# A change to a kernel

A Trainium2 kernel in raw Bass. Each change is traced through the code before it is run; then its result is given, and at the end why.

## The inputs

From the reference program:

~~~python
D_MODEL = 2048
BATCH = 1
SEQ = 256
DEPTH = 1
DEC_BATCH = 8
DEC_SEQ = 1
PAST_LEN = 2048
PAGE_SIZE = 128
D_MIX = D_MODEL
D_HGRN = D_MIX // 2
HGRN_DK = 128
HGRN_DV = 128
HGRN_HEADS = D_HGRN // HGRN_DV
D_FORGET = HGRN_HEADS * HGRN_DK
D_POOL = D_MIX - D_HGRN
POOL_WINDOWS = (2, 4, 8, 16)
N_POOL = len(POOL_WINDOWS)
D_PG = D_POOL // N_POOL
POOL_BUF = max(POOL_WINDOWS) - 1
D_IN = 2 * D_FORGET + 2 * D_HGRN + D_POOL
D_FF = -(-(8 * D_MODEL) // (3 * 256)) * 256
PLE_DIM = 256
CHUNK = 16
EPS = 1e-6
kernel_name = "hymba_hgrn2_multiscale_pool_decoder"
_drawn_inputs = setup_inputs
def setup_inputs(seed: int = 0) -> dict:
    key = jax.random.key(seed)
    ks = jax.random.split(key, 20)
    f32 = jnp.float32
    def nrm(k, shape, scale):
        return jax.random.normal(k, shape, f32) * scale
    def gain(k, shape):
        return 1.0 + 0.02 * jax.random.normal(k, shape, f32)
    return {
        'x_prompt': nrm(ks[0], (BATCH, SEQ, D_MODEL), 1.0),
        'x_sample': nrm(ks[1], (DEC_BATCH, DEC_SEQ, D_MODEL), 1.0),
        'state_hgrn': nrm(ks[2], (DEPTH, DEC_BATCH, HGRN_HEADS, HGRN_DK, HGRN_DV), 0.5),
        'state_pool': nrm(ks[3], (DEPTH, DEC_BATCH, POOL_BUF, D_POOL), 1.0),
        'p_prompt': nrm(ks[4], (DEPTH, BATCH, SEQ, PLE_DIM), 1.0),
        'p_sample': nrm(ks[5], (DEPTH, DEC_BATCH, DEC_SEQ, PLE_DIM), 1.0),
        'g_mix': gain(ks[6], (DEPTH, D_MODEL)),
        'w_in': nrm(ks[7], (DEPTH, D_MODEL, D_IN), D_MODEL ** -0.5),
        'lb_logits': nrm(ks[8], (DEPTH, D_FORGET), 0.5),
        'g_head': gain(ks[9], (DEPTH, HGRN_DV)),
        'w_pool': nrm(ks[10], (DEPTH, N_POOL, D_PG, D_PG), D_PG ** -0.5),
        'pool_scale': gain(ks[11], (DEPTH, D_POOL)),
        'w_out': nrm(ks[12], (DEPTH, D_MIX, D_MODEL), D_MIX ** -0.5),
        'g_ffn': gain(ks[13], (DEPTH, D_MODEL)),
        'w_gate_up': nrm(ks[14], (DEPTH, D_MODEL, 2 * D_FF), D_MODEL ** -0.5),
        'w_down': nrm(ks[15], (DEPTH, D_FF, D_MODEL), D_FF ** -0.5),
        'w_ple': nrm(ks[16], (DEPTH, PLE_DIM, D_MODEL), PLE_DIM ** -0.5),
        'g_ple': gain(ks[17], (DEPTH, D_MODEL)),
        'w_ple_gate': nrm(ks[18], (DEPTH, D_MODEL, D_MODEL), D_MODEL ** -0.5),
        'g_final': gain(ks[19], (D_MODEL,)),
    }
def setup_inputs(seed=0):
    import zlib
    import numpy as np
    out = dict(_drawn_inputs(seed))
    spreads = {}
    factors = {'g_head': 7.106, 'pool_scale': 5.444, 'g_ffn': 4.746, 'g_ple': 7.438, 'g_final': 2.91}
    for name, (base, spread) in spreads.items():
        noise = np.random.default_rng([zlib.crc32(name.encode()), seed]).standard_normal(out[name].shape)
        drawn = base * np.exp(spread * noise) if base else spread * noise
        out[name] = __import__('jax').numpy.asarray(drawn.astype(out[name].dtype))
    for name, factor in factors.items():
        out[name] = (out[name] * factor).astype(out[name].dtype)
    return out
~~~

## The kernel

This version passes the check below. Parts that the changes do not touch are left out, as marked.

~~~python
from contextlib import ExitStack
import numpy as np
import concourse.bass as bass
from concourse import mybir
ALU = mybir.AluOpType
ACT = mybir.ActivationFunctionType
F32 = mybir.dt.float32
F16 = mybir.dt.float16
U8 = mybir.dt.uint8
P = 128
D = 2048
KT = D // P
SEQ = 256
NSAMP = 8
TOK = SEQ + NSAMP
HEADS = 8
# ... lines 17 to 26 left out
COLS = 512
BLOCK_KT = 2
TPG = COLS // P
RAW_SLOTS = 4
HL_SLOTS = 8
AHEAD = 4
# ... lines 33 to 50 left out
    def __init__(self, prev, groups, bpg, closed=False, vstep=None, after_pad=0, dmas=1,
                 narrow=False, by_block=False, tpg=TPG):
        self.dmas, self.narrow = dmas, narrow
        self.groups, self.bpg, self.closed, self.after_pad = groups, bpg, closed, after_pad
# ... lines 55 to 97 left out
for _ in range(OUT_GROUPS - 1):
# ... lines 99 to 101 left out
for _ in range(OUT_GROUPS):
# ... lines 103 to 106 left out
S_DOWN = Stage(S_FFN, D // 256, FT // 4, vstep=FT // 4 + 1, by_block=True, tpg=2)
S_GATE = Stage(S_DOWN, 4, 8, after_pad=1, narrow=True)
# ... lines 109 to 112 left out
IN_KIND = ("q", "f", "v", "q", "f", "v", "g", "g", "u", "u")
IN_HALF = (0, 0, 0, 1, 1, 1, 0, 1, 0, 1)
IN_GATED = (0, 1, 3, 4, 6, 7)
IN_BLOCKS = S_IN.b_end
# ... lines 117 to 123 left out
X_TURN_AT, X_LOAD_AT, PT_AT, CONST_AT = 42, 16, 16, 8
# ... lines 125 to 146 left out
JOBS = [("xs", "dve"), ("xq", "dve"), ("vec", "dve")]
JOBS += [(f"n1_{k}", "dve") for k in range(KT)]
for _b in range(MIX_END):
    if _b == PT_AT:
        JOBS += [(f"pt_{k}", "dve") for k in range(2)]
    for _c in range(QUADS):
# ... lines 153 to 159 left out
        elif _r == 16:
            JOBS += [(f"cr_{_c}", "dve")]
        elif _r in (18, 19):
            JOBS += [(f"ks_{2 * _c + _r - 18}", "dve")]
        elif _r in (20, 21):
            JOBS += [(f"o_{2 * _c + _r - 20}", "act")]
        elif _r == 22:
            JOBS += [(f"sf_{_c}", "act")]
    for _p in range(PAIRS):
        _r = _b - SAMPLE_AT[_p]
        if _r == 0:
            JOBS += [(f"kv_{_p}", "act")]
        elif _r in (2, 4):
            JOBS += [(f"ou_{_p}_{_r - 2 + j}", "dve") for j in range(2)]
        elif _r == 10:
            JOBS += [(f"os_{_p}", "dve")]
    if _b == BUF_AT:
        JOBS += [("sb", "dve")]
    if _b in U_LAST_AT:
        JOBS += [(f"ut_{U_LAST_AT.index(_b)}", "act")]
    if _b == OSS_AT:
        JOBS += [("oss", "dve")]
    if _b in O_MIX_AT:
# ... lines 183 to 191 stand in the diff
LATE_COLS, LAST_COLS = slice(P, TOK), slice(0, P)
SUMS_BEHIND, LAST_TURNS_BEHIND, JOBS_BEHIND = 30, 8, 6
JOB = {name: n for n, (name, _) in enumerate(JOBS)}
JOB_BANKS = 4
MASKS = P + 2 * (P - 2)
def job_value(name):
    return JOB[name] + 1
def drained_value(n):
    return sum(e == JOBS[n][1] for _, e in JOBS[:n + 1])
def drain_of(name):
    return JOBS[JOB[name]][1], drained_value(JOB[name])
def build(nc, io):
    with ExitStack() as ctx:
        def sb(name, shape, dt=F32):
            return ctx.enter_context(nc.sbuf_tensor(name, shape, dt))
        def sem(name):
            return ctx.enter_context(nc.semaphore(name))
        raw = sb("raw", [P, RAW_SLOTS, BLOCK_KT * COLS])
        hl = sb("hl", [P, 2, HL_SLOTS * BLOCK_KT * COLS], F16)
# ... lines 211 to 214 left out
        big = sb("big", [P, 6 * HEADS * TOK])
        hid = sb("hid", [P, KT * TOK])
        n_hi = nrm[:, 0:KT * TOK // 2].bitcast(F16).rearrange("p (k t) -> p k t", t=TOK)
        n_lo = nrm[:, KT * TOK // 2:].bitcast(F16).rearrange("p (k t) -> p k t", t=TOK)
# ... lines 219 to 223 left out
        h_all = hid[:, :].rearrange("p (k t) -> p k t", t=TOK)
# ... lines 225 to 229 left out
        def part(n):
            return big[:, n * HEADS * TOK:(n + 1) * HEADS * TOK].rearrange("p (h t) -> p h t", t=TOK)
# ... lines 232 to 234 left out
        ff_hi = big[:, 0:FFW].bitcast(F16).rearrange("p (k t) -> p k t", t=TOK)
        ff_lo = big[:, FFW:2 * FFW].bitcast(F16).rearrange("p (k t) -> p k t", t=TOK)
        xn_tok = big[:, 0:2 * D].rearrange("p (a d) -> p a d", a=2)
        ple_tok = big[:, 3 * D:3 * D + 2 * PLE].rearrange("p (a d) -> p a d", a=2)
        ple_smp = big[0:NSAMP, 3 * D + 2 * PLE:3 * D + 3 * PLE]
        vec_rows = big[0:NVEC, 3 * D + 3 * PLE:3 * D + 3 * PLE + P]
        junk = big[:, 4 * D:5 * D]
        masks_f = big[:, 5 * D:5 * D + MASKS]
        spare = xe[:, KT * TOK:]
        comb = spare[:, 0:2 * TOK]
        comb2 = comb.rearrange("p (a t) -> p a t", a=2)
        u2 = spare[:, 2 * TOK:2 * TOK + HALF_T]
# ... lines 247 to 252 stand in the diff
        scores = mix[:, 0:1024].rearrange("p (a h t) -> p a h t", a=2, h=4)
        k_end16 = mix[:, 1536:2560].bitcast(F16).rearrange("p (n h a d) -> p n h a d", n=2, h=4, a=2)
        v16 = mix[:, 2560:3584].bitcast(F16).rearrange("p (n h a v) -> p n h a v", n=2, h=4, a=2)
        sc16 = xe[:, 4160:5696].bitcast(F16).rearrange("p (n a h t) -> p n a h t", n=2, a=3, h=4)
        kv_smp = xe[:, 0:512].bitcast(F16).rearrange("p (s h j d) -> p s h j d", s=2, h=2, j=2)
# ... lines 258 to 280 left out
        ident = sb("ident", [P, P])
# ... lines 282 to 328 left out
        landed = [sem(f"landed{s}") for s in range(RAW_SLOTS)]
        hi_done, lo_done, used = sem("hi_done"), sem("lo_done"), sem("used")
        acc_done, acc_free = sem("acc_done"), sem("acc_free")
        gate_ready = sem("gate_ready")
        job_done = sem("job_done")
        drained = {"act": sem("drained_act"), "dve": sem("drained_dve")}
        x_in = [sem("x_in0"), sem("x_in1"), sem("x_in_smp")]
        id_in, c_in, v_in, p_in, buf_in = sem("id_in"), sem("c_in"), sem("v_in"), sem("p_in"), sem("buf_in")
        state_in = [sem("state_in0"), sem("state_in1")]
        state_out = [sem("state_out0"), sem("state_out1")]
        stored, buf_stored = sem("stored"), sem("buf_stored")
        const_ready, idle_ready, xq_ready, ns_ready = sem("const_ready"), sem("idle_ready"), sem("xq_ready"), sem("ns_ready")
        xs_ready, ns_hi = sem("xs_ready"), sem("ns_hi")
        x_blk_in, masks_ready, x_ready = sem("x_blk_in"), sem("masks_ready"), sem("x_ready")
        sq_ready, mean_ready, rstd_ready, xn_ready = sem("sq_ready"), sem("mean_ready"), sem("rstd_ready"), sem("xn_ready")
        n_hi_ready, n_ready, n_odd = sem("n_hi_ready"), sem("n_ready"), sem("n_odd")
        q16_ready, s_hi_ready, s_lo_ready = sem("q16_ready"), sem("s_hi_ready"), sem("s_lo_ready")
        lev_ready, tot_ready, zero_ready = sem("lev_ready"), sem("tot_ready"), sem("zero_ready")
        tok_hi, sc_ready = sem("tok_hi"), sem("sc_ready")
        sf_out = sem("sf_out")
        pool_ready, pd_hi_ready, pd_ready = sem("pool_ready"), sem("pd_hi_ready"), sem("pd_ready")
        mix_tmp, mix_hi, mix_ready = sem("mix_tmp"), sem("mix_hi"), sem("mix_ready")
        chain = sem("chain")
        esum_ready, hsq_ready, diag_ready = sem("esum_ready"), sem("hsq_ready"), sem("diag_ready")
# ... lines 353 to 358 stand in the diff
        t_ready, sum_ready, p1_ready, up_chain, ff_hi_ready = (
            sem(n) for n in ("t_ready", "sum_ready", "p1_ready", "up_chain", "ff_hi_ready"))
        down_sums, down_p1, h_ready, nh_ready = (sem(n) for n in ("down_sums", "down_p1", "h_ready", "nh_ready"))
        half_done = sem("half_done")
        named = {"used": used, "acc_done": acc_done}
        def ntmp(k):
            return (a32, tg32)[k % 4 // 2][:, k % 2, :]
        def y_bank(eng, name):
            eng.wait_ge(job_done, job_value(name))
            return wrk[:, JOB[name] % JOB_BANKS, :]
        def y_cols(c):
            return slice(Y_GROUPS[c][0] * P, (Y_GROUPS[c][-1] + 1) * P)
        def late_bank(n, cols):
            return n if cols is LATE_COLS else n - LATE_TILES[0]
        def wait_tile(eng, st, i, n, j=0):
            name, value = st.tile_done(i, n, j)
            eng.wait_ge(named[name], value)
        def rows(ap):
            return ap.rearrange("o (k p) n -> p (o k) n", p=P)
# ... lines 378 to 383 stand in the diff
            def load(st, i, j, src, first=False):
                if not first:
                    sp.wait_ge(lo_done, st.block(i, j) - st.raw_before(i, j) + 1)
                s = st.raw_slot(j)
                dst = raw[:, s, :]
                if st.dmas == 2:
                    dst = dst.rearrange("p (k s n) -> p k s n", k=BLOCK_KT, s=2)
                    for half in range(2):
                        sp.dma_start(dst[:, :, half, :], src[:, :, half, :]).then_inc(landed[s], 16)
                    return
                if len(src.shape) == 3:
                    dst = dst.rearrange("p (k n) -> p k n", k=src.shape[1])
                elif len(src.shape) == 4:
                    dst = dst.rearrange("p (g k n) -> p g k n", g=src.shape[1], k=src.shape[2])
                sp.dma_start(dst, src).then_inc(landed[s], 16)
            def std(w):
                return lambda i, j: w[:, 2 * j:2 * j + 2, bass.ds(i * COLS, COLS)]
# ... lines 401 to 404 left out
            sp.dma_start(x_tok[:, 0, :], io["x_prompt"][0, 0:P, :]).then_inc(x_in[0], 16)
            sp.dma_start(x_tok[:, 1, :], io["x_prompt"][0, P:SEQ, :]).then_inc(x_in[1], 16)
# ... lines 407 to 415 left out
            for i, st in enumerate(S_OUT_P):
                for j in range(4):
                    load(st, 0, j, std(w_out)(i, 4 + j))
            for j in range(4):
                load(S_PLE, 0, j, w_ple[:, :, j * COLS:(j + 1) * COLS])
            for j in range(8):
                load(S_FFN0, 0, j, w_gu[:, 2 * j:2 * j + 2, :, 0:256])
            with sp.Fori(0, S_FFN.groups) as i:
                for j in range(8):
                    load(S_FFN, i, j, gate_up(i, j))
            with sp.Fori(0, S_DOWN.groups) as i:
                for j in range(S_DOWN.bpg):
                    load(S_DOWN, i, j, w_down[:, 4 * j:4 * j + 4, bass.ds(i * 256, 256)])
            for j in range(8):
                load(S_GATE, 0, j, std(w_gate)(0, j))
            with sp.Fori(1, S_GATE.groups - 1) as i:
                for j in range(8):
# ... lines 433 to 438 stand in the diff
            sp.wait_ge(drained["act"], drain_of("yp_3_1")[1])
            sp.dma_start(io["y_prompt"][0, P:SEQ, Y_EARLY:], y_tok[:, 1, Y_EARLY:]).then_inc(stored, 16)
            sp.wait_ge(drained["act"], drain_of("yq")[1])
            sp.dma_start(io["y_sample"].rearrange("b o (k d) -> (b o k) d", d=P), y_smp).then_inc(stored, 16)
            for n, cols in enumerate((slice(0, Y_CUT), slice(Y_CUT, Y_LATE))):
                sp.wait_ge(y_scaled, 3 + n)
                sp.dma_start(io["y_prompt"][0, 0:P, cols], y_tok[:, 0, cols]).then_inc(stored, 16)
            sp.wait_ge(stored, 16 * 6)
            sp.wait_ge(buf_stored, 16 * 3)
            sp.wait_ge(sf_out, 16 * QUADS)
            sp.wait_ge(state_out[0], 16 * PAIRS)
            sp.wait_ge(state_out[1], 16 * PAIRS)
        @block.gpsimd
        def _(pool):
# ... lines 453 to 455 left out
            for name, n in VEC_ROWS:
                at = VEC_AT[name][0]
                src = io[name].rearrange("a (k p) -> (a k) p", p=P) if name != "g_final" else \
                    io[name].rearrange("(k p) -> k p", p=P)
                pool.dma_start(vec_rows[at:at + n, :], src).then_inc(v_in, 16)
# ... lines 461 to 465 left out
            pool.wait_ge(drained["dve"], drain_of(f"n1_{KT - 1}")[1])
# ... lines 467 to 472 left out
            def x_blocks(ns):
                for n in ns:
                    m, q = n // 4, n % 4
                    pool.wait_ge(lo_done, X_LOAD_AT + AHEAD + 2 * n // 3)
                    src = io["x_prompt"][0, 32 * m:32 * m + 32, :].rearrange("r (k q f) -> r k q f", q=4, f=32)
                    pool.dma_start(x_blk[32 * q:32 * q + 32, :, 32 * m:32 * m + 32], src[:, :, q, :]).then_inc(x_blk_in, 16)
# ... lines 479 to 484 left out
            for p in range(PAIRS):
                for h in (2 * p, 2 * p + 1):
                    pool.wait_ge(drained["dve"], drain_of(f"ou_{p}_3")[1])
# ... lines 488 to 496 left out
                if p == 1:
                    pool.wait_ge(job_done, job_value("sb"))
# ... lines 499 to 501 left out
            pool.wait_ge(drained["act"], drain_of("ut_1")[1])
            pool.dma_start(io["new_pool_prompt"][0, 0, :, :], u_last[0:POOL_BUF, :]).then_inc(buf_stored, 16)
            pool.dma_start(io["new_pool_sample"][0, :, POOL_BUF - 1, :], u_last[POOL_BUF:, :]).then_inc(buf_stored, 16)
            for k in range(1, KT, 2):
# ... lines 506 to 511 stand in the diff
                act.wait_ge(landed[st.raw_slot(j)], 16 * st.landed(i, j))
                b = st.block(i, j)
                if not (isinstance(b, int) and b < HL_SLOTS):
                    act.wait_ge(used, b - st.hl_before(i, j) + 1)
                nc.scalar.activation(hi[:, st.hl_slot(j, half), :], raw[:, st.raw_slot(j), :], ACT.Copy,
# ... lines 517 to 529 left out
            def group(st, i, evac, nxt=None, between=None, done=AHEAD, late=0):
                for j in range(done, st.bpg):
                    split(st, i, j)
                    if between and j == AHEAD + 1:
                        between()
                if nxt is None:
                    for j in range(AHEAD - late):
                        split(st, i + 1, j)
                else:
                    for j in range(min(AHEAD, nxt.bpg)):
                        split(nxt, 0, j)
                evac()
                for j in range(AHEAD - late, AHEAD):
                    split(st, i + 1, j)
            def wait_job(name):
                act.wait_ge(job_done, job_value(name))
            act.dma_start(ident[:], io["c_ident"]).then_inc(id_in, 16)
# ... lines 547 to 559 left out
            def x_scaled(c):
                cols = slice(c * COLS, (c + 1) * COLS)
                nc.scalar.activation(xn_tok[:, 1, cols], x_tok[:, 1, cols], ACT.Copy, scale=rs10[:, 1:2]).then_inc(xn_act, 1)
            x_scaled(0)
            act.wait_ge(xs_ready, 1)
            nc.scalar.activation(n_hi[:, :, SEQ:TOK], xs_n, ACT.Copy).then_inc(ns_hi, 1)
# ... lines 566 to 579 left out
            def evict_in(i):
# ... lines 581 to 585 left out
                dst = v_all if IN_KIND[i] == "v" else u_all
                for n in range(TPG):
                    wait_tile(act, S_IN, i, n)
                    if IN_KIND[i] == "v":
# ... lines 590 to 592 left out
                        nc.scalar.activation(smp, acc[:, n, SEQ:TOK], ACT.Copy, scale=C_N).then_inc(acc_free, 1)
# ... lines 594 to 596 left out
            def pack_keys(c, l):
                if l == 0:
                    act.wait_ge(acc_free, TPG * (3 * c + 2))
                    if c:
                        wait_job(f"lv_{c - 1}_{LEVELS - 2}")
                        act.wait_ge(drained["act"], drain_of(f"o_{2 * c - 1}")[1])
                else:
                    act.wait_ge(lev_ready, 16 * c + 2 * l + 1)
                    wait_job(f"lv_{c}_{l - 1}")
                k = k_all[:, 4 * c:4 * c + 4, 0:SEQ].rearrange("p h (a n s k) -> p a h n s k", a=2, s=2, k=1 << l)
                to = k_pack.rearrange("p h (n s k) -> p h n s k", s=2, k=1 << l)
# ... lines 608 to 610 left out
            def quad_part(c, r):
                if r in range(0, 14, 2):
                    pack_keys(c, r // 2)
                if r in (9, 11):
                    name = f"vt_{2 * c + (r - 9) // 2}"
                    wait_job(name)
                    nc.scalar.activation(v16[:, 0, r - 9:r - 7], wrk[:, JOB[name] % JOB_BANKS, :]
                                         .rearrange("p (h a v) -> p h a v", h=2, a=2), ACT.Copy, scale=TSCALE).then_inc(tok_hi, 1)
                elif r == 16:
                    wait_job(f"cr_{c}")
                    nc.scalar.activation(sc16[:, 0, 2], wrk[:, JOB[f"cr_{c}"] % JOB_BANKS, :]
                                         .rearrange("p (h t) -> p h t", h=4), ACT.Copy, scale=TSCALE).then_inc(tok_hi, 1)
                elif r == 17:
                    act.wait_ge(drained["dve"], drain_of(f"lv_{c}_{LEVELS - 2}")[1])
                    nc.scalar.activation(sc16[:, 0, 0:2], scores, ACT.Copy, scale=TSCALE).then_inc(tok_hi, 1)
                elif r in (18, 19):
                    name = f"ks_{2 * c + r - 18}"
                    wait_job(name)
                    nc.scalar.activation(k_end16[:, 0, 2 * r - 36:2 * r - 34], wrk[:, JOB[name] % JOB_BANKS, :]
                                         .rearrange("p (h a v) -> p h a v", h=2, a=2), ACT.Copy, scale=TSCALE).then_inc(tok_hi, 1)
                elif r in (20, 21):
                    p = 2 * c + r - 20
                    wait_job(f"o_{p}")
                    if p:
                        act.wait_ge(drained["act"], drain_of(f"o_{p - 1}")[1])
# ... lines 636 to 640 left out
                    nc.scalar.activation(o_tok[:, 2 * p:2 * p + 2], o_ps, ACT.Copy, scale=C_T).then_inc(drained["act"], 1)
# ... lines 642 to 650 left out
            def sample_part(p, r):
                if r == 0:
# ... lines 653 to 655 left out
                    nc.scalar.activation(kv_smp, wrk[:, JOB[f"kv_{p}"] % JOB_BANKS, :].bitcast(F16)
                                         .rearrange("p (s h j d) -> p s h j d", s=2, h=2, j=2), ACT.Copy)\
                        .then_inc(drained["act"], 1)
                elif r in (5, 6):
                    h = 2 * p + r - 5
                    act.wait_ge(drained["dve"], drain_of(f"ou_{p}_3")[1])
                    if p:
                        wait_job(f"os_{p - 1}")
                    nc.scalar.activation(s_hi[h % 2], state[:, h % 2], ACT.Copy).then_inc(s_hi_ready, 1)
# ... lines 665 to 674 left out
            def square_h(i):
                for n in range(TPG):
                    act.wait_ge(acc_free, S_OUT_P[i].tile(0, n) + 1)
                    act.wait_ge(out_chain, i * TPG + (n + 1))
                    nc.scalar.activation(gate_t[:, n, :], h_all[:, i * TPG + n, :], ACT.Square).then_inc(hsq_ready, 1)
            for b in range(MIX_END):
# ... lines 681 to 693 left out
                if b in U_LAST_AT:
                    n = U_LAST_AT.index(b)
                    wait_job(f"ut_{n}")
                    nc.scalar.activation(u_last[:, n * 512:(n + 1) * 512],
                                         wrk[0:POOL_BUF + NSAMP, JOB[f"ut_{n}"] % JOB_BANKS, :], ACT.Copy)\
                        .then_inc(drained["act"], 1)
                if b == PD_HI_AT:
                    act.wait_ge(pool_ready, len(WINDOWS))
                    act.wait_ge(pd_ready, 1)
                    nc.scalar.activation(pd_hi, pd_all, ACT.Copy, scale=NSCALE).then_inc(pd_hi_ready, 1)
# ... lines 704 to 714 left out
            for j in range(4):
# ... lines 716 to 724 left out
                for k in ((), range(0, 2), range(2, 6), range(6, KT))[j]:
# ... lines 726 to 728 left out
                    nc.scalar.activation(n_hi[:, k, :], ntmp(k), ACT.Copy).then_inc(n_hi_ready, 1)
# ... lines 730 to 735 left out
            def ff_high(i):
                act.wait_ge(ffn_chain, i + 1)
                nc.scalar.activation(ff_hi[:, bass.ds(i * 2, 2), :], a32[:], ACT.Copy).then_inc(ff_hi_ready, 1)
            def ffn_group(i, nxt, i_nxt):
# ... lines 740 to 749 left out
                nc.scalar.activation(comb[:, 0:HALF_T], banks[1].p1, ACT.Copy).then_inc(p1_ready, 1)
# ... lines 751 to 753 left out
            def next_high(i):
                act.wait_ge(h_ready, i + 1)
                at = bass.ds(i * 2, 2)
                nc.scalar.activation(n_hi[:, at, :], h_all[:, at, :], ACT.Copy, scale=HSCALE).then_inc(nh_ready, 1)
            def down_group(i, half, nxt, first=False):
# ... lines 759 to 772 left out
                if not first:
                    act.wait_ge(used, S_DOWN.block(i, S_DOWN.bpg - 1) + (1 if nxt is S_DOWN else 0))
                    nc.scalar.activation(comb[:, 0:HALF_T], banks[half].p1, ACT.Copy).then_inc(down_p1, 1)
            down_group(0, 0, S_DOWN, first=True)
            down_group(1, 1, S_DOWN)
            with act.Fori(1, S_DOWN.groups // 2 - 1) as i:
                down_group(i * 2, 0, S_DOWN)
                down_group(i * 2 + 1, 1, S_DOWN)
            down_group(S_DOWN.groups - 2, 0, S_DOWN)
            down_group(S_DOWN.groups - 1, 1, S_GATE)
            act.wait_ge(e_ready, KT)
            group(S_GATE, 0, lambda: gates(S_GATE, 0, range(TPG), C_H), between=lambda: next_high(S_DOWN.groups - 1))
# ... lines 785 to 806 stand in the diff
            nc.scalar.activation(rs[:, 1:3], rs[:, 1:3], ACT.Sqrt).then_inc(rstd_ready, 1)
            late_sigmoid(2, LAST_COLS, 3)
            act.wait_ge(rs_final, 1)
            nc.scalar.activation(y_tok[:, 1, Y_LATE:], y_bank(act, "yp_3_1"), ACT.Copy, scale=rs[:, 1:2])\
                .then_inc(drained["act"], 1)
            nc.scalar.activation(y_smp, y_bank(act, "yq")[:, 0:P], ACT.Copy, scale=rs[:, 2:3]).then_inc(drained["act"], 1)
# ... lines 813 to 816 left out
            nc.scalar.activation(y_tok[:, 0, Y_LATE:], y_bank(act, "yp_3_0"), ACT.Copy, scale=rs[:, 0:1])\
                .then_inc(drained["act"], 1)
            act.wait_ge(drained["act"], drain_of("yp_3_0")[1])
            act.dma_start(io["y_prompt"][0, 0:P, Y_LATE:], y_tok[:, 0, Y_LATE:]).then_inc(stored, 16)
        @block.vector
        def _(dve):
            links = [0]
            stt, ts, tt = nc.vector.scalar_tensor_tensor, nc.vector.tensor_scalar, nc.vector.tensor_tensor
            def link(ins):
                if isinstance(ins, str):
                    dve.wait_ge(drained["dve"], drain_of(ins)[1])
# ... lines 828 to 835 left out
            def group(st, i, evac, nxt=None, between=None, done=AHEAD, late=0):
                later = [(st, i, j) for j in range(done, st.bpg)]
                later += [(st, i + 1, j) for j in range(AHEAD - late)] if nxt is None else \
                    [(nxt, 0, j) for j in range(min(AHEAD, nxt.bpg))]
                for n, s in enumerate(later):
                    split(*s)
                    if between:
                        between(n)
                evac()
                for j in range(AHEAD - late, AHEAD):
                    split(st, i + 1, j)
            def wait_job(name):
                dve.wait_ge(job_done, job_value(name))
# ... lines 849 to 852 left out
            def token_rstd(name, n):
                ts(ss[:, 0:2], bank(name)[:, 0:2], 1.0 / D, EPS, ALU.mult, ALU.add)
                link(drain(ts(ss[0:NSAMP, 2:3], bank(name)[0:NSAMP, 2:3], 1.0 / D, EPS, ALU.mult, ALU.add), name))
# ... lines 856 to 858 left out
            def rstd_row(name, n):
                link(drain(ts(h_sq, bank(name)[:, 0:TOK], 1.0 / D, EPS, ALU.mult, ALU.add), name))
# ... lines 861 to 863 left out
            def drain(ins, name):
                ins.then_inc(drained["dve"], 1)
                return name
# ... lines 867 to 880 left out
            link(drain(nc.vector.tensor_copy(x_s, bank("xs")[:, 0:KT * NSAMP].rearrange("p (k b) -> p k b", b=NSAMP)), "xs"))
# ... lines 882 to 885 left out
            drain(ts(ss10[:, 2:], bank("xq")[:, 0:NSAMP], 1.0 / D, EPS, ALU.mult, ALU.add), "xq")
# ... lines 887 to 889 left out
            dve.wait_ge(drained["dve"], drain_of("xq")[1])
            nc.vector.reciprocal(rs10, ss10).then_inc(mean_ready, 1)
            wait_job("vec")
            drain(nc.vector.tensor_copy(vec[:], bank("vec")[:, 0:NVEC]), "vec")
            dve.wait_ge(drained["dve"], drain_of("vec")[1])
# ... lines 895 to 915 left out
            tt(n_lo[:, :, SEQ:TOK], xs_n, n_hi[:, :, SEQ:TOK], ALU.subtract).then_inc(ns_ready, 1)
            for k in range(KT):
# ... lines 918 to 924 left out
                drain(stt(n_lo[:, k, 0:SEQ], bank(f"n1_{k}")[:, 0:SEQ], gm8[:, k:k + 1], n_hi[:, k, 0:SEQ],
# ... lines 926 to 1006 left out
            def sample_halves(c):
# ... lines 1008 to 1013 left out
                src = [x[:, hs, SEQ:TOK].unsqueeze(3).to_broadcast([P, 4, NSAMP, 2]) for x in (k_all, v_all)]
# ... lines 1015 to 1025 left out
            def take_scores(c, l):
                name = f"lv_{c}_{l}"
                dve.wait_ge(drained["dve"], drain_of(f"lv_{c}_{l - 1}" if l else f"dg_{c}_1")[1])
                src = bank(name).rearrange("p (h a k) -> p a h k", h=4, a=2)
# ... lines 1030 to 1088 left out
            def window(g):
# ... lines 1090 to 1093 left out
                dst = win[0]
# ... lines 1095 to 1097 left out
                while m < w:
                    last, dst = dst, win[n % 2]
# ... lines 1100 to 1148 left out
            for b in range(MIX_END):
# ... lines 1150 to 1224 left out
                if b in range(X_TURN_AT, X_TURN_AT + KT // 2):
                    ks = slice(2 * (b - X_TURN_AT), 2 * (b - X_TURN_AT) + 2)
# ... lines 1227 to 1292 left out
            def token_sums(t, x, f):
                r11, r21, r12, r22 = quarters(x)
                t1, t3, t2, t4 = (t[:, :, k] for k in range(4))
                dst, x, y, op = ((t1, r12, r11, ALU.subtract), (t3, r12, r22, ALU.add), (t2, t1, r22, ALU.add),
# ... lines 1297 to 1392 left out
            def next_low(i):
                dve.wait_ge(nh_ready, i + 1)
                at = bass.ds(i * 2, 2)
                stt(n_lo[:, at, :], h_all[:, at, :], HSCALE, n_hi[:, at, :], ALU.mult, ALU.subtract).then_inc(n_ready, 2)
# ... lines 1397 to 1489 left out
            def gate_tile(i, n, summed=True):
                dve.wait_ge(gate_ready, i * TPG + (SIG_GATE + n + 1))
                h = tile_of(h_all, i, n)
                stt(tg32[:, 0, :], gate_t[:, n, :], one(g_ple, i, n), tile_of(e_all, i, n),
                    ALU.mult, ALU.mult).then_inc(acc_free, 1)
                dve.wait_ge(acc_free, S_GATE.tile(i, n) + 1)
# ... lines 1496 to 1501 left out
            def evac_gate(i):
                for n in range(TPG):
                    gate_tile(i, n)
            at, n = VEC_AT["g_ple"]
            g_ple = vec[:, at:at + n]
            gf = VEC_AT["g_final"][0]
            g_fin = vec[:, gf:gf + KT]
            def gained(i, ns=range(TPG)):
                for n in ns:
# ... lines 1511 to 1524 stand in the diff
                stt(t, gate_t[:, n, cols], one(g_ple, last_gate, n), tile_of(e_all, last_gate, n)[:, cols],
                    ALU.mult, ALU.mult).then_inc(tail_chain, 1)
                dve.wait_ge(tail_chain, at + 1)
                tt(h, h, t, ALU.add).then_inc(tail_chain, 1)
# ... lines 1529 to 1533 left out
            def late_gain(n, toks):
                h = tile_of(h_all, last_gate, n)[:, toks]
                ts(h, h, one(g_fin, last_gate, n), None, ALU.mult).then_inc(hg_part, 1)
            def late_rstd(name, at, n, cols, value):
                v, r = ss[:, cols], rs[:, cols]
                wait_job(name)
                link(drain(ts(v, bank(name)[:, 0:n], 1.0 / D, EPS, ALU.mult, ALU.add), name))
                nc.vector.reciprocal(r, v).then_inc(mean_ready, 1)
                dve.wait_ge(rstd_ready, at)
                newton(r, v, rt[:, 0:n]).then_inc(rs_final, 1)
                dve.wait_ge(rs_final, value)
            def scaled(a, cols):
                ts(y_tok[:, a, cols], y_tok[:, a, cols], rs[:, a:a + 1], None, ALU.mult).then_inc(y_scaled, 1)
# ... lines 1547 to 1561 stand in the diff
            dve.wait_ge(tail_chain, 7)
            both = [x[:, SEQ:TOK].unsqueeze(2).to_broadcast([P, NSAMP, KT]) for x in (h_ssq, h_sq)]
            tt(smp_sums.rearrange("p (b k) -> p b k", k=KT), both[0], both[1], ALU.add).then_inc(tail_chain, 1)
            late_gain(2, slice(P, SEQ))
            dve.wait_ge(tail_chain, 6)
            late_gain(3, slice(P, SEQ))
# ... lines 1568 to 1574 stand in the diff
            late_gain(2, LAST_COLS)
# ... lines 1576 to 1582 stand in the diff
        def _(pe):
            mm = nc.tensor.matmul
            def first_block(small):
                for kk in range(BLOCK_KT):
                    pe.wait_ge(drained["dve"], drain_of(f"n1_{kk}")[1])
                    for n in range(TPG):
                        out, cols = acc[:, n, 0:TOK], slice(kk * COLS + n * P, kk * COLS + (n + 1) * P)
                        mm(out, hi[:, 0, cols], n_hi[:, kk, :], start=kk == 0, stop=False)
                        mm(out, hi[:, 0, cols], n_lo[:, kk, :], start=False, stop=False)
                        last = mm(out, lo[:, 0, cols], n_hi[:, kk, :], start=False, stop=False)
# ... lines 1593 to 1595 left out
                for _ in small:
                    pass
            def stream(st, i, x_hi, x_lo, ready=None, layout=None, sigmoid_frees=False, woven=None, blocks=None):
                for j in range(blocks or st.bpg):
                    pe.wait_ge(lo_done, st.block(i, j) + 1)
                    if ready:
                        ready(j)
                    small = woven(j) if woven else iter(())
                    narrow = st.one_tile(i)
                    if st is S_IN and j == 0 and i == 0:
                        first_block(small)
                        continue
                    for n in (j // 2,) if narrow else range(TPG):
                        if j == 0 or st.closed or (narrow and j % 2 == 0):
                            t = st.tile(i, n, j)
                            if st is S_IN and IN_KIND[i - 1] == "f":
                                pe.wait_ge(gate_ready, TPG * IN_GATED.index(i - 1) + n + 1)
                            elif sigmoid_frees:
                                pe.wait_ge(gate_ready, t - (S_GATE.t0 - SIG_GATE) - (TPG - 1))
                            elif not (isinstance(t, int) and t < TPG):
                                pe.wait_ge(acc_free, t - (TPG - 1))
                        out = acc[:, n, 0:TOK]
                        for kk in range(8 if narrow else BLOCK_KT):
                            at, kt = layout(j, n, kk) if layout else (kk * COLS + n * P, BLOCK_KT * j + kk)
                            if narrow:
                                at, kt = kk * P, 8 * (j % 2) + kk
                            wh = hi[:, st.hl_slot(j), at:at + P]
                            wl = lo[:, st.hl_slot(j), at:at + P]
                            first = kk == 0 and (j == 0 or st.closed)
                            final = kk == BLOCK_KT - 1 and (j == st.bpg - 1 or st.closed)
                            if narrow:
                                first, final = kk == 0 and j % 2 == 0, kk == 7 and j % 2 == 1
                            mm(out, wh, x_hi[:, kt, :], start=first, stop=False)
                            next(small, None)
                            mm(out, wh, x_lo[:, kt, :], start=False, stop=False)
                            next(small, None)
                            last = mm(out, wl, x_hi[:, kt, :], start=False, stop=final)
                            if narrow:
                                if kk == 7:
                                    last.then_inc(used, 1)
                            elif kk == BLOCK_KT - 1:
                                if n == TPG - 1:
                                    last.then_inc(used, 1)
                                elif final:
                                    last.then_inc(acc_done, 1)
                            next(small, None)
                    for _ in small:
                        pass
# ... lines 1644 to 1647 left out
            def job(name):
                n = JOB[name]
                if n >= JOB_BANKS:
                    pe.wait_ge(drained[JOBS[n - JOB_BANKS][1]], drained_value(n - JOB_BANKS))
                return wrk[:, n % JOB_BANKS, :]
# ... lines 1653 to 1663 left out
            last.then_inc(job_done, 1)
# ... lines 1665 to 1667 left out
            mm(job("xq")[:, 0:NSAMP], ones[:], xs_ssq, start=True, stop=True).then_inc(job_done, 1)
            idle_matmuls(IDLE_MMS[2])
            pe.wait_ge(v_in, 16 * len(VEC_ROWS))
            nc.tensor.transpose(job("vec")[:, 0:NVEC], vec_rows, ident[0:NVEC, 0:NVEC]).then_inc(job_done, 1)
# ... lines 1672 to 1676 left out
            def n_features(k):
# ... lines 1678 to 1683 left out
                nc.tensor.transpose(out[:, P:SEQ], xn_tok[:, 1, k * P:(k + 1) * P], ident[:]).then_inc(job_done, 1)
# ... lines 1685 to 1688 left out
            def first_ready(j):
                if j == 0:
                    pe.wait_ge(ns_ready, 1)
                else:
                    pe.wait_ge(drained["dve"], drain_of(f"n1_{2 * j + 1}")[1])
# ... lines 1694 to 1698 left out
            def ple_features():
# ... lines 1700 to 1705 left out
                for k, out in enumerate(outs):
                    nc.tensor.transpose(out[:, SEQ:TOK], ple_smp[:, k * P:(k + 1) * P], ident[0:NSAMP, 0:NSAMP])\
                        .then_inc(job_done, 1)
# ... lines 1709 to 1780 left out
            def pair_out(p):
# ... lines 1782 to 1784 left out
                for h in range(2):
                    hq = 2 * (p % 2) + h
                    for q, parts in enumerate(((0,), (2, 1))):
                        dst = out[:, (2 * h + q) * P:(2 * h + q + 1) * P]
# ... lines 1789 to 1888 left out
            def out_ready(j):
                if j == 0:
                    pe.wait_ge(drained["dve"], drain_of("ot_1")[1])
                    pe.wait_ge(mix_ready, 2)
                if j == 2:
                    pe.wait_ge(drained["dve"], drain_of(f"ot_{PAIRS - 1}")[1])
            for i, st in enumerate(S_OUT_O):
# ... lines 1896 to 1899 left out
                stream(st, 0, m_hi, m_lo, ready=out_ready if i == 0 else None,
                       woven=lambda j: behind(JOBS_BEHIND, in_jobs(IN_BLOCKS + 4 * i + j)))
# ... lines 1902 to 1904 left out
            def token_sums(name, summed, value):
# ... lines 1906 to 1910 left out
                last.then_inc(job_done, 1)
            def sum_h(j):
                if j == 1:
                    token_sums("hs", out_chain, TPG + KT)
                if j == 2:
# ... lines 1916 to 1918 left out
                    mm(out[:, SEQ:TOK], ones[0:NSAMP, :], diag_smp, start=True, stop=True).then_inc(job_done, 1)
# ... lines 1920 to 1975 left out
            mm(out[:, 0:TOK], ones[:], e_ssq, start=True, stop=True).then_inc(job_done, 1)
# ... lines 1977 to 2010 left out
                    down_block(i, half, j, plain, final)
            down_group(0, 0, plain=True)
            down_group(1, 1)
            with pe.Fori(1, S_DOWN.groups // 2 - 1) as i:
                down_group(i * 2, 0)
# ... lines 2016 to 2037 stand in the diff
                for j in (2 * n, 2 * n + 1):
                    pe.wait_ge(lo_done, S_GATE.block(last_gate, j) + 1)
                    for kk in range(8):
                        kt, slot = 8 * (j % 2) + kk, S_GATE.hl_slot(j)
                        wh, wl = hi[:, slot, kk * P:(kk + 1) * P], lo[:, slot, kk * P:(kk + 1) * P]
                        begin = j == 2 * n and kk == 0
                        end = j == 2 * n + 1 and kk == 7
                        mm(out, wh, n_hi[:, kt, cols], start=begin, stop=False)
                        next(small, None)
                        mm(out, wh, n_lo[:, kt, cols], start=False, stop=False)
                        next(small, None)
                        last = mm(out, wl, n_hi[:, kt, cols], start=False, stop=end)
                        if not end:
                            next(small, None)
                last.then_inc(tail_acc, 1)
                for _ in small:
                    pass
            def late_sums():
                out = job("ya")
                pe.wait_ge(tail_chain, 8)
                for src in (h_ssq, h_sq):
                    mm(out[:, 0:1], src[:, P:SEQ], ones[:, 0:1], start=src is h_ssq, stop=src is h_sq)
                mm(out[:, 1:2], smp_sums, ones[:, 0:1], start=True, stop=True).then_inc(job_done, 1)
                yield
                out = job("yp_3_1")
                for n, k in enumerate(range(12, 16)):
                    if k >= 14:
                        pe.wait_ge(hg_part, k - 13)
                    last = nc.tensor.transpose(out[:, n * P:(n + 1) * P], h_all[:, k, P:SEQ], ident[:])
                    if k == 15:
                        last.then_inc(job_done, 1)
                    yield
# ... lines 2070 to 2076 stand in the diff
            def last_turns(ks):
                for k in ks:
                    last = nc.tensor.transpose(turns[:, (k - 12) * P:(k - 11) * P], h_all[:, k, 0:P], ident[:])
                    if k == 15:
                        last.then_inc(job_done, 1)
                    yield
            pe.wait_ge(hg_ready, KT - 2)
            late_pass(3, LAST_COLS, behind(LAST_TURNS_BEHIND, last_turns((12, 13))))
# ... lines 2085 to 2087 left out
            for _ in last_turns((14,)):
                pass
            pe.wait_ge(tail_chain, 15)
            mm(sums[:, 0:1], h_sq[:, LAST_COLS], ones[:, 0:1], start=False, stop=True).then_inc(job_done, 1)
            pe.wait_ge(hg_part, 5)
            for _ in last_turns((15,)):
# ... lines 2094 to 2116 left out
def kernel(**inputs):
# ... lines 2118 to 2122 left out
    for name, a in given.items():
        arrays[f"in_{name}_dram"] = a
        io[name] = nc.dram_tensor(f"in_{name}_dram", a.shape, mybir.dt.from_np(a.dtype), kind="ExternalInput").ap()
    for name, shape in _OUTS:
        io[name] = nc.dram_tensor(f"out_{name}_dram", shape, F32, kind="ExternalOutput").ap()
# ... lines 2128 to 2130 left out
~~~

## The check

Each version is built for the chip and then run in the instruction-level simulator with its race detector on. The run must end, and the outputs must be finite and agree with the reference within bounds. A version can fail by a data race, a semaphore race, a deadlock, NaN or inf, wrong values, a read of memory that it has not written, or a refusal by the build. The simulator fills memory that was never written with NaN and refuses most reads of bytes that still belong to an earlier tile. The race detector takes semaphore waits and drains, with what follows from them, as order. Queue order serves between TensorE's matmuls and transposes, except in the row-tile case below; on another engine it does not order a compute instruction's write after an earlier compute instruction's read, whatever the distance. It also counts as data races, when nothing orders them, two engines on one PSUM bank and 32-partition quadrant, reads included; two matmuls from different row tiles of one tiling mode into one bank and quadrant; and two Pool instructions in which different Q7 cores both read or both write the same 16 partitions, the cores being counted from each operand's start partition. A wait on an engine's compute instruction covers its earlier compute instructions. Most reads of SBUF or PSUM bytes last written under another tensor's name are refused, padding included.

## Change 1, to the kernel above

~~~diff
--- before.py
+++ after.py
@@ -183,9 +183,6 @@
         JOBS += [(f"ot_{O_MIX_AT.index(_b)}", "dve")]
 JOBS += [("hs", "dve"), ("hb", "dve"), ("es", "dve")]
 Y_GROUPS = (range(0, 4), range(4, 8), range(8, 12))
-Y_AT = (1, 3, 5)
-for _c in range(3):
-    JOBS += [(f"yp_{_c}_0", "dve"), (f"yp_{_c}_1", "act")]
 JOBS += [("ya", "dve"), ("yp_3_1", "act"), ("yq", "act"), ("yb", "dve"), ("yp_3_0", "act")]
 Y_LATE, Y_CUT, Y_EARLY = 12 * P, 6 * P, 8 * P
 LATE_TILES = (2, 3)
@@ -247,6 +244,8 @@
         e_sq, e_ssq = (spare[:, 660 + n * TOK:660 + (n + 1) * TOK] for n in range(2))
         x_blk = big[:, 4 * HEADS * TOK:4 * HEADS * TOK + KT * SEQ].rearrange("p (k t) -> p k t", t=SEQ)
         y_tok = big[:, 0:2 * D].rearrange("p (a d) -> p a d", a=2)
+        y_blk = big[:, 5 * D // 2:5 * D // 2 + 12 * SEQ].rearrange("p (c m k f) -> p c m k f", c=3, m=8, f=32)
+        y_rows = nc.dram_tensor("y_rows", (3, 32, 8, COLS), F32, kind="Internal").ap()
         h_smp, y_smp = (big[:, 2 * D + n * P:2 * D + (n + 1) * P] for n in range(2))
         pd_hi = big[:, 0:HEADS * TOK // 2].bitcast(F16).rearrange("p (k t) -> p k t", t=TOK)
         pd_lo = big[:, HEADS * TOK // 2:HEADS * TOK].bitcast(F16).rearrange("p (k t) -> p k t", t=TOK)
@@ -353,6 +352,8 @@
         out_chain, ffn_chain, down_chain, gate_chain = (sem(n) for n in ("out_chain", "ffn_chain", "down_chain", "gate_chain"))
         e_rstd, e_ready, osq_ready, kv4_ready, xn_bc, rs_final = sem("e_rstd"), sem("e_ready"), sem("osq_ready"), sem("kv4_ready"), sem("xn_bc"), sem("rs_final")
         y_scaled = sem("y_scaled")
+        y_turned, y_in = sem("y_turned"), sem("y_in")
+        y_out = [sem(f"y_out{c}") for c in range(3)]
         tail_acc, tail_sig, tail_chain, hg_part = sem("tail_acc"), sem("tail_sig"), sem("tail_chain"), sem("hg_part")
         rs0_ready, xn_act, packed = sem("rs0_ready"), sem("xn_act"), sem("packed")
         ff_ready, hg_ready, xn_o = sem("ff_ready"), sem("hg_ready"), sem("xn_o")
@@ -378,6 +379,16 @@
         w_in, w_out, w_ple, w_down, w_gate = (rows(io[n]) for n in ("w_in", "w_out", "w_ple", "w_down", "w_ple_gate"))
         w_gu = io["w_gate_up"].rearrange("o (k p) (s n) -> p (o k) s n", p=P, s=2)
         w_pool = io["w_pool"].rearrange("o g (k p) n -> p (o g) k n", p=P)
+        def y_turns(queue, c):
+            queue.wait_ge(y_turned, 2 * (c + 1))
+            for q in range(4):
+                dst = y_rows[c].rearrange("r m (k q f) -> q r (m k) f", q=4, f=32)[q]
+                src = y_blk[32 * q:32 * q + 32, c].rearrange("r m k f -> r (m k) f")
+                queue.dma_start(dst, src).then_inc(y_out[c], 16)
+            queue.wait_ge(y_out[c], 16 * 4)
+            for a in range(2):
+                for m in range(4):
+                    queue.dma_start(y_tok[32 * m:32 * m + 32, a, y_cols(c)], y_rows[c, :, 4 * a + m, :]).then_inc(y_in, 16)
         block = ctx.enter_context(nc.Block())
         @block.sync
         def _(sp):
@@ -433,6 +444,7 @@
                     load(S_GATE, i, j, std(w_gate)(i, j))
             for j in range(8):
                 load(S_GATE, S_GATE.groups - 1, j, one_tile(w_gate)(S_GATE.groups - 1, j))
+            y_turns(sp, len(Y_GROUPS) - 1)
             sp.wait_ge(y_scaled, 1)
             sp.dma_start(io["y_prompt"][0, P:SEQ, 0:Y_EARLY], y_tok[:, 1, 0:Y_EARLY]).then_inc(stored, 16)
             sp.wait_ge(y_scaled, 2)
@@ -506,6 +518,8 @@
                 pool.wait_ge(n_hi_ready, KT + k + 1)
                 pool.wait_ge(xn_ready, X_SCALED + k + 1)
                 nc.gpsimd.tensor_tensor(n_lo[:, k, :], ntmp(k), n_hi[:, k, :], ALU.subtract).then_inc(n_odd, 1)
+            for c in range(len(Y_GROUPS) - 1):
+                y_turns(pool, c)
         @block.scalar
         def _(act):
             def split(st, i, j, half=0):
@@ -785,22 +799,16 @@
             with act.Fori(1, S_GATE.groups - 1) as i:
                 group(S_GATE, i, lambda: gates(S_GATE, i, range(TPG), C_H, reuse=True))
             last = S_GATE.groups - 1
-            def y_taken(c):
-                nc.scalar.activation(y_tok[:, 1, y_cols(c)], y_bank(act, f"yp_{c}_1")[:, 0:len(Y_GROUPS[c]) * P], ACT.Copy)\
-                    .then_inc(drained["act"], 1)
             def late_sigmoid(n, cols, value):
                 act.wait_ge(tail_acc, value)
                 src = acc[:, late_bank(n, cols), cols]
                 nc.scalar.activation(gate_t[:, n, cols], src, ACT.Sigmoid, scale=C_H).then_inc(tail_sig, 1)
             split(S_GATE, last, 4)
             split(S_GATE, last, 5)
-            y_taken(0)
             gates(S_GATE, last, (0,), C_H, reuse=True)
             split(S_GATE, last, 6)
             split(S_GATE, last, 7)
-            y_taken(1)
             gates(S_GATE, last, (1,), C_H, reuse=True)
-            y_taken(2)
             late_sigmoid(2, LATE_COLS, 1)
             late_sigmoid(3, LATE_COLS, 2)
             act.wait_ge(mean_ready, 6)
@@ -1511,14 +1519,17 @@
                     dve.wait_ge(gate_chain, (i * TPG + n) * 3 + 2)
                     h = tile_of(h_all, i, n)[:, 0:SEQ]
                     ts(h, h, one(g_fin, i, n), None, ALU.mult).then_inc(hg_ready, 1)
+            def turned(c):
+                for n in range(2):
+                    dve.wait_ge(hg_ready, c * TPG + (2 * n + 2))
+                    of = h_all[:, c * TPG + 2 * n:c * TPG + 2 * n + 2, 0:SEQ].rearrange("p k (m f) -> p k m f", f=32)
+                    to = y_blk[:, c, :, 2 * n:2 * n + 2, :].rearrange("p m k f -> p k m f")
+                    nc.vector.transpose(to, of).then_inc(y_turned, 1)
             group(S_GATE, 0, lambda: (dve.wait_ge(e_ready, KT), evac_gate(0)),
                   between=lambda n: next_low(S_DOWN.groups - 1) if n == 1 else None)
-            with dve.Fori(1, S_GATE.groups - 1) as i:
-                group(S_GATE, i, lambda: evac_gate(i), between=lambda n: gained(i - 1) if n == 5 else None)
+            for i in range(1, S_GATE.groups - 1):
+                group(S_GATE, i, lambda: evac_gate(i), between=lambda n: (gained(i - 1), turned(i - 1)) if n == 5 else None)
             last_gate = S_GATE.groups - 1
-            def y_taken(c):
-                n = len(Y_GROUPS[c]) * P
-                drain(nc.vector.tensor_copy(y_tok[:, 0, y_cols(c)], y_bank(dve, f"yp_{c}_0")[:, 0:n]), f"yp_{c}_0")
             def late_tile(n, cols, sig, at, summed):
                 dve.wait_ge(tail_sig, sig)
                 h, t, sq = tile_of(h_all, last_gate, n)[:, cols], tg32[:, 0, cols], h_sq[:, cols]
@@ -1547,15 +1558,13 @@
             split(S_GATE, last_gate, 4)
             gained(last_gate - 1)
             split(S_GATE, last_gate, 5)
-            y_taken(0)
+            turned(last_gate - 1)
             gate_tile(last_gate, 0)
             split(S_GATE, last_gate, 6)
             split(S_GATE, last_gate, 7)
             gained(last_gate, (0,))
-            y_taken(1)
             gate_tile(last_gate, 1)
             gained(last_gate, (1,))
-            y_taken(2)
             dve.wait_ge(gate_chain, (last_gate * TPG + 2) * 3)
             late_tile(2, LATE_COLS, 1, 0, True)
             late_tile(3, LATE_COLS, 2, 4, False)
@@ -1568,7 +1577,7 @@
             tt(h_smp.rearrange("p (b k) -> p b k", k=KT), h_all[:, :, SEQ:TOK].rearrange("p k b -> p b k"),
                g_fin.unsqueeze(1).to_broadcast([P, NSAMP, KT]), ALU.mult).then_inc(hg_part, 1)
             late_rstd("ya", 7, 2, slice(1, 3), 1)
-            dve.wait_ge(drained["act"], drain_of("yp_2_1")[1])
+            dve.wait_ge(y_in, 16 * 8 * len(Y_GROUPS))
             scaled(1, slice(0, Y_EARLY))
             scaled(1, slice(Y_EARLY, Y_LATE))
             late_tile(2, LAST_COLS, 3, 8, True)
@@ -1576,7 +1585,6 @@
             late_tile(3, LAST_COLS, 4, 12, False)
             late_gain(3, LAST_COLS)
             late_rstd("yb", 8, 1, slice(0, 1), 2)
-            dve.wait_ge(drained["dve"], drain_of("yp_2_0")[1])
             scaled(0, slice(0, Y_CUT))
             scaled(0, slice(Y_CUT, Y_LATE))
         @block.tensor
@@ -2016,22 +2024,11 @@
                 down_group(i * 2 + 1, 1)
             down_group(S_DOWN.groups - 2, 0)
             down_group(S_DOWN.groups - 1, 1, final=True)
-            def y_transposes(c):
-                ks = Y_GROUPS[c]
-                pe.wait_ge(hg_ready, ks[-1] + 1)
-                for a in range(2):
-                    out = job(f"yp_{c}_{a}")
-                    for n, k in enumerate(ks):
-                        last = nc.tensor.transpose(out[:, n * P:(n + 1) * P], h_all[:, k, a * P:(a + 1) * P], ident[:])
-                        if k == ks[-1]:
-                            last.then_inc(job_done, 1)
-                        yield
             stream(S_GATE, 0, n_hi, n_lo, ready=lambda j: pe.wait_ge(n_ready, KT // 2 + 2 * j + 2))
             with pe.Fori(1, S_GATE.groups - 1) as i:
                 stream(S_GATE, i, n_hi, n_lo, sigmoid_frees=True)
             last_gate = S_GATE.groups - 1
-            stream(S_GATE, last_gate, n_hi, n_lo, sigmoid_frees=True, blocks=2 * LATE_TILES[0],
-                   woven=lambda j: y_transposes(Y_AT.index(j)) if j in Y_AT else iter(()))
+            stream(S_GATE, last_gate, n_hi, n_lo, sigmoid_frees=True, blocks=2 * LATE_TILES[0])
             def late_pass(n, cols, small):
                 out = acc[:, late_bank(n, cols), cols]
                 pe.wait_ge(gate_ready, SIG_GATE + last_gate * TPG + (n + 1 - TPG if cols is LATE_COLS else n - 1))
@@ -2070,7 +2067,7 @@
                 pe.wait_ge(hg_part, 3)
                 nc.tensor.transpose(job("yq")[:, 0:P], h_smp, ident[:]).then_inc(job_done, 1)
                 yield
-            late_pass(2, LATE_COLS, y_transposes(2))
+            late_pass(2, LATE_COLS, iter(()))
             late_pass(3, LATE_COLS, iter(()))
             late_pass(2, LAST_COLS, behind(SUMS_BEHIND, late_sums()))
             sums, turns = job("yb"), job("yp_3_0")
~~~

### Trace

**Step 1, hunks in order.**
- JOBS loses six `yp_{0..2}_{0,1}` entries, so the later names shift in `JOB % JOB_BANKS`.
- New: view `y_blk` in `big`, DRAM tensor `y_rows`, semaphores `y_turned`, `y_in`, `y_out[3]`.
- New helper `y_turns(queue, c)`: four stores to DRAM, a wait, eight loads into `y_tok`.
- SP runs `y_turns(sp, 2)` after its last weight load. Pool runs `y_turns` for 0 and 1 at its end.
- ACT loses `y_taken` (three calls with `job_done` waits).
- DVE gains `turned(c)`; the gate loop is unrolled; `y_taken` goes; the wait before `scaled(1, ...)` becomes `y_in >= 16*8*3`, and the wait before `scaled(0, ...)` goes.
- PE loses `y_transposes` and its `hg_ready` waits.

**Step 2, space for `y_blk`.** It spans floats 5120 to 8192 of `big` (12672 wide). `y_tok` is 0..4096 and `h_smp`, `y_smp` are 4096..4352, so these are disjoint. D_FF is 5632, FT 44, FFW 44*264/2 = 5808, so `ff_hi` and `ff_lo` cover 0..11616 and overlap it. Can the down matmuls still be reading? `turned(0)` follows `gained(0)` and `evac_gate(0)`, whose `dve.wait_ge(gate_ready, ...)` is met by ACT after `acc_done` of a gate tile. The Trainium skill (TensorE page) says matmuls start and complete in program order, and the down matmuls precede the gate ones. The earlier ff writers fed those matmuls. The overlap is ordered for the Pool DMAs into `y_tok` too, since they wait on `y_turned`.

**Step 3, index algebra.** 3072/(3*8*32) gives k=4. In `turned`, `of` is [128, 2, 8, 32] with strides 264, 32, 1; `to` has k stride 32, m stride 128, f stride 1, the same shape. Blocks of 32x32 give `y_blk[32q+r, c, m, k, f] = h[32q+f, 4c+k, 32m+r]`. The DRAM destination has feature k*128+q*32+f; merging (m k) works because 4*128 = 512 is m's stride. The source merges likewise, 4*32 = 128. Loads put `y_rows[c, :, 4a+m, :]` into partitions 32m.., so token = 128a+32m+r and column = 512c+feature. For c=0, a=1, m=0, r=0: block 4, token 128. Correct. No DMA destination names an element twice, and SBUF partitions step only in dim 0.

**Step 4, is the transpose legal?** The VectorE page allows 32x32 blocks, SBUF to SBUF. Input and output each have three free dims, innermost 32. The Trainium skill does not say how many dims this transpose takes. Partition starts are 0, so all four quadrants transpose independently, as the algebra needs. No printed line refuses it.

**Step 5, counts.** `gained` adds four to `hg_ready` per group. `turned(0)` waits 2, 4; `turned(1)` 6, 8; `turned(2)` 10, 12. PE's remaining `hg_ready >= KT - 2` = 14 is 12 plus `gained(last_gate, (0,))` and `(1,)`. `y_turned` reaches 2, 4, 6, matching `2 * (c + 1)`. Each `y_out[c]` gets 4*16 = 64 and is waited at 64. `y_in` gets 3*8*16 = 384, waited only at 384, so completions from two queues cannot meet it early. The DMA page requires the full count before a dependent DMA; the 64 wait supplies it.

**Step 6, the unrolled loop.** `range(1, 3)` gives i=1, 2. `later` has 4+4 entries, so n==5 occurs once each: groups 0 and 1 are gained and turned. Group 2 comes after `split(S_GATE, last_gate, 4)` and `5`. The lambdas run in their own iteration. Integer group indices already pass through `split` and `gate_tile` for groups 0 and 3. The ACT and PE loops have their own registers and use absolute semaphore values.

**Step 7, the waits removed from ACT.** `late_sigmoid(2, LATE_COLS, 1)` overwrites `gate_t[:, 2, ...]`. Has DVE finished group 2's `stt(tg32[:, 0, :], gate_t[:, n, :], ...)`? Before, `y_taken(2)` ordered this via `hg_ready` 12. Now the sigmoid waits `tail_acc` 1, from a PE pass that begins with `pe.wait_ge(lo_done, S_GATE.block(last_gate, 4) + 1)`. DVE's `split(S_GATE, last_gate, 4)` stands after `evac_gate(2)`, so its completion covers those reads, n=3 included. The `gates(..., reuse=True)` calls for tiles 0 and 1 are the loop's own form; their body is left out.

**Step 8, the waits removed from PE.** `yp_3_1` reads tiles 12 and 13 of `h_all` after `pe.wait_ge(tail_chain, 8)`, which covers `gained(last_gate, (1,))`; 14 and 15 wait `hg_part`. Nothing printed rewrites columns 0:SEQ of `h_all` tiles 0..11 after `gained`, so the transposes' reads are safe.

**Step 9, banks.** Now `yp_3_1` frees from `hs`, `yq` from `hb`, `yb` from `es`, `yp_3_0` from `ya`. `ya` takes the bank of the job before `hs`. FFN may have used `wrk` banks in lines left out; those PSUM reads precede the gate stage on ACT and DVE, and `tail_chain` 8 with the `gate_ready` waits stands before PE's first write. `drained_value` is computed, and the drains remain in list order: DVE `ya`, `yb`; ACT `yp_3_1`, `yq`, `yp_3_0`.

**Step 10, deadlock.** DVE issues `turned(2)` and drains `ya` before `dve.wait_ge(y_in, ...)`. SP reaches `y_turns` after loads needing only earlier `lo_done`. Pool ends its `n_odd` loop in the FFN norm. PE's `job("yp_3_0")` needs `ya` drained, which precedes the `y_in` wait. No cycle.

**Step 11, the ends.** `scaled` on both halves follows `y_in` 384. ACT's writes to `y_tok[..., Y_LATE:]` start at column 1536 = 3*512, disjoint from the loads. Stores still number six: five on SP, one on ACT. The largest added DMA has 32*32 = 1024 runs of 128 bytes, far under the 65,535 per-engine limit on SP; on Pool the rings are finite, but 1024 per DMA looks small.

**Step 12, weighing.** No fault was found. The riskiest access is the late sigmoid over `gate_t`, closed by the `lo_done` wait in `late_pass`; next is the four-dimensional transpose, whose acceptance is not shown. The forecast is that the version passes.

Verdict before the run: it passes the check (chance of passing: 80 in 100).

### Result

The version failed with a semaphore race.

~~~text
SemaphoreRace: SP (I-591) increments semaphore 174:y_in from 256 to 272 and is not ordered after Pool (I-12282)'s wait for it >= 256, which can be met by Pool (I-788) (incremented it to 144), Pool (I-789) (incremented it to 160), Pool (I-790) (incremented it to 176), Pool (I-791) (incremented it to 192), Pool (I-792) (incremented it to 208), Pool (I-793) (incremented it to 224), Pool (I-794) (incremented it to 240), Pool (I-795) (incremented it to 256) and also by Pool (I-789) (incremented it to 160), Pool (I-790) (incremented it to 176), Pool (I-791) (incremented it to 192), Pool (I-792) (incremented it to 208), Pool (I-793) (incremented it to 224), Pool (I-794) (incremented it to 240), Pool (I-795) (incremented it to 256) and this update: on hardware the wait may pass after either.
~~~

## Trying a fix

The message sets SP's raise of `y_in` from 256 to 272 against a Pool wait for at least 256. `y_turns` makes eight loads of 16 each: Pool's calls for 0 and 1 give 256, SP's call for 2 gives 128. No printed line has Pool wait on `y_in`; number I-12282 and the value, exactly Pool's own total, suggest a closing wait added by the build, likely. SP's first load, I-591, can stand in for Pool's last one, I-795, because nothing orders it after that wait or after all eight loads it may replace. The change set this off by sharing one semaphore between two queues; step 5 weighed only DVE's wait for 384. Each wait must count one queue's loads. One semaphore per `c`, as `y_out` has, supplies that, and DVE then waits for 128 on each.

~~~diff
--- before.py
+++ after.py
@@ -353,5 +353,6 @@
         e_rstd, e_ready, osq_ready, kv4_ready, xn_bc, rs_final = sem("e_rstd"), sem("e_ready"), sem("osq_ready"), sem("kv4_ready"), sem("xn_bc"), sem("rs_final")
         y_scaled = sem("y_scaled")
-        y_turned, y_in = sem("y_turned"), sem("y_in")
+        y_turned = sem("y_turned")
+        y_in = [sem(f"y_in{c}") for c in range(3)]
         y_out = [sem(f"y_out{c}") for c in range(3)]
         tail_acc, tail_sig, tail_chain, hg_part = sem("tail_acc"), sem("tail_sig"), sem("tail_chain"), sem("hg_part")
@@ -389,5 +390,5 @@
             for a in range(2):
                 for m in range(4):
-                    queue.dma_start(y_tok[32 * m:32 * m + 32, a, y_cols(c)], y_rows[c, :, 4 * a + m, :]).then_inc(y_in, 16)
+                    queue.dma_start(y_tok[32 * m:32 * m + 32, a, y_cols(c)], y_rows[c, :, 4 * a + m, :]).then_inc(y_in[c], 16)
         block = ctx.enter_context(nc.Block())
         @block.sync
@@ -1578,5 +1579,6 @@
                g_fin.unsqueeze(1).to_broadcast([P, NSAMP, KT]), ALU.mult).then_inc(hg_part, 1)
             late_rstd("ya", 7, 2, slice(1, 3), 1)
-            dve.wait_ge(y_in, 16 * 8 * len(Y_GROUPS))
+            for y_sem in y_in:
+                dve.wait_ge(y_sem, 16 * 8)
             scaled(1, slice(0, Y_EARLY))
             scaled(1, slice(Y_EARLY, Y_LATE))
~~~

Each `y_in[c]` is raised by one queue only, eight times 16, so a wait for Pool's own count can no longer be met by an SP load. DVE still waits for all 24 loads before `scaled`. Two more semaphores are taken beside number 174, which should still fit. The remaining risk is a data race hidden behind the first message, likely around the reused part of `big`; the steps on order argue against one, so passing is expected. Chance of passing: 85 in 100.

The patched version passed the check.

The run confirms that with one `y_in[c]` per group the race is gone and no second fault shows; it does not show who writes the Pool wait, and the patched version was not run on a chip. The patch cures the fault and gives up only two more semaphores.

Two wordings in the try are false. "stand in for Pool's last one, I-795": the message's second list keeps I-795 and leaves out I-788. "Each wait must count one queue's loads": as to the semaphore race this is too wide, since DVE's wait for 384 counts both queues and leaves no increment uncounted.

## Why change 1 failed

The rule is the check's: an increment that a `>=` wait does not count makes no semaphore race with it if it is ordered after the wait, or after the increments that the wait counted. SP's loads wait for DVE's `y_turned`, for SP's own `y_out[2]` and, earlier in its queue, for `lo_done`; none of these comes after Pool's wait or Pool's loads, so they have neither order. DVE's wait for the full total leaves no increment uncounted.

Before the change no DMA filled these columns of `y_tok`. ACT and DVE copied them from PSUM, each raising its own `drained` semaphore, so no count mixed two queues.

On a chip the Pool wait could pass with one of its loads unfinished, by the DMA page's warning on DMAs sharing a semaphore. DVE's read of `y_tok` is still held to 384, so wrong output seems unlikely; what the Pool wait guards is not printed, and this was not run.

The trace in hindsight. Step 5 went wrong: "`y_in` gets 3*8*16 = 384, waited only at 384, so completions from two queues cannot meet it early." That holds for DVE's wait, but "waited only at 384" was taken from the written waits alone, and the message shows a Pool wait at 256. The step noticed two queues and asked only about DVE's threshold, never whether each queue's own share was distinguishable.

The printed warning sign was `y_turns(pool, c)` beside `y_turns(sp, len(Y_GROUPS) - 1)` with one `y_in`, while the same helper already kept `y_out[c]` apart per group. The Trainium skill's DMA page, with its rule of one semaphore per in-flight slot, pointed at the same place; step 5 cited that page only for the full count.

Step 12 then ranked the `gate_t` overwrite and the transpose's shape as the riskiest items and left the shared semaphore out. Steps 3 and 4, on the index algebra and the transpose's shape, hold: the patched version keeps both and passes.

To carry over. When a change lets two queues issue DMAs that increment one semaphore with no order between them, check each queue's own total as a possible wait value, not only the grand total that the consumer waits for.
